# A change to a kernel

A Trainium2 kernel in Tile. Each change is traced through the code before it is run; then its result is given, and at the end why.

## The inputs

From the reference program:

~~~python
D_MODEL = 1024
BATCH = 1
SEQ = 512
DEPTH = 2
GRID_W = 64
CTX_LEN = 256
HEAD_DIM = 64
ATTN_DIM = D_MODEL // 2
N_Q_HEADS = ATTN_DIM // HEAD_DIM
N_KV_HEADS = N_Q_HEADS // 4
Q_PER_KV = N_Q_HEADS // N_KV_HEADS
KV_DIM = N_KV_HEADS * HEAD_DIM
GMLP_DIM = D_MODEL - ATTN_DIM
GMLP_GROUP_DIM = 128
N_GMLP_GROUPS = GMLP_DIM // GMLP_GROUP_DIM
CHUNK = 128
MIX_DIM = ATTN_DIM + GMLP_DIM
IN_DIM = ATTN_DIM + 2 * KV_DIM + 2 * GMLP_DIM
FF_DIM = 4 * D_MODEL
Q_BLOCK = 128
ROPE_THETA = 10000.0
EPS = 1e-6
N_MOD = 6
kernel_name = "hybrid_gmlp_gqa_prefix_dit"
_drawn_inputs = setup_inputs
def setup_inputs(seed: int = 0) -> dict:
    key = jax.random.key(seed)
    ks = jax.random.split(key, 17)
    f32 = jnp.float32
    nrm = lambda k, shape, s: (jax.random.normal(k, shape, f32) * s)
    gain = lambda k, shape: 1.0 + 0.02 * jax.random.normal(k, shape, f32)
    return {
        "x": nrm(ks[0], (BATCH, SEQ, D_MODEL), 1.0),
        "c": nrm(ks[1], (BATCH, D_MODEL), 1.0),
        "ctx": nrm(ks[2], (BATCH, CTX_LEN, D_MODEL), 1.0),
        "c_ctx": nrm(ks[3], (D_MODEL,), 1.0),
        "w_mod": nrm(ks[4], (DEPTH, D_MODEL, N_MOD * D_MODEL), D_MODEL ** -0.5),
        "b_mod": nrm(ks[5], (DEPTH, N_MOD * D_MODEL), 0.02),
        "norm1_g": gain(ks[6], (DEPTH, D_MODEL)),
        "w_in": nrm(ks[7], (DEPTH, D_MODEL, IN_DIM), D_MODEL ** -0.5),
        "q_norm_g": gain(ks[8], (DEPTH, HEAD_DIM)),
        "k_norm_g": gain(ks[9], (DEPTH, HEAD_DIM)),
        "gmlp_norm_g": gain(ks[10], (DEPTH, GMLP_DIM)),
        "w_spatial": nrm(ks[11], (DEPTH, N_GMLP_GROUPS, CHUNK, CHUNK), CHUNK ** -0.5),
        "b_spatial": gain(ks[12], (DEPTH, N_GMLP_GROUPS, CHUNK)),
        "w_out": nrm(ks[13], (DEPTH, MIX_DIM, D_MODEL), MIX_DIM ** -0.5),
        "norm2_g": gain(ks[14], (DEPTH, D_MODEL)),
        "w_ff1": nrm(ks[15], (DEPTH, D_MODEL, FF_DIM), D_MODEL ** -0.5),
        "w_ff2": nrm(ks[16], (DEPTH, FF_DIM, D_MODEL), FF_DIM ** -0.5),
    }
def setup_inputs(seed=0):
    import zlib
    import numpy as np
    out = dict(_drawn_inputs(seed))
    spreads = {}
    factors = {'ctx': 3.367,
     'norm1_g': 4.145,
     'q_norm_g': 8.0,
     'k_norm_g': 8.0,
     'gmlp_norm_g': 7.095,
     'b_spatial': 7.271,
     'norm2_g': 2.863}
    for name, (base, spread) in spreads.items():
        noise = np.random.default_rng([zlib.crc32(name.encode()), seed]).standard_normal(out[name].shape)
        drawn = base * np.exp(spread * noise) if base else spread * noise
        out[name] = __import__('jax').numpy.asarray(drawn.astype(out[name].dtype))
    for name, factor in factors.items():
        out[name] = (out[name] * factor).astype(out[name].dtype)
    return out
~~~

## The kernel

This version passes the check below. Parts that the changes do not touch are left out, as marked.

~~~python
from contextlib import ExitStack, nullcontext
import numpy as np
import concourse.bass as bass
import concourse.tile as tile
from concourse import mybir
from concourse._compat import with_exitstack
F32 = mybir.dt.float32
F32R = mybir.dt.float32r
I32 = mybir.dt.int32
AF = mybir.ActivationFunctionType
ALU = mybir.AluOpType
AX = mybir.AxisListType
D = 1024
KT = 8
SEQ = 512
CTX = 256
T = SEQ + CTX
DEPTH = 2
HD = 64
EPS = 1e-6
GELU_A = 0.044715
GELU_S = GELU_A * float(np.sqrt(2.0 / np.pi))
PK1 = {"c": (0, 8), "cc": (8, 16), "bmod": (16, 112), "ng": (112, 144), "gn": (144, 152), "ident": (152, 280), "sel": (280, 312)}
PK2 = {"qg": (0, 64), "kg": (64, 128), "bs": (128, 640)}
PAR = {"KF": 1, "XO": 1, "MS": 3, "KB": 6, "S0": 200.0, "S2": 1.0, "BK": 1, "CS": 0, "S1": 2400.0, "NS": 2, "CX": 0,
       "FM0": 'DA', "FM1": '', "FC": 7, "MP": [0, 1], "YC": [0, 1], "YK": [0], "RM": {}, "WP": ['out1', 'out0'],
# ... lines 27 to 33 stand in the diff
    return lambda: left.pop()() if left else None
class Flow:
    def __init__(self):
        self.vt = 0.0
        self.todo = []
        self.n = 0
        self.fillers = []
        self.busy = False
    def defer(self, delay, fn):
        self.n += 1
        self.todo.append((self.vt + delay, self.n, fn))
        self.todo.sort(key=lambda e: e[:2])
    def tick(self, ns=0.0):
        self.vt += ns
        if self.busy:
            return
        self.busy = True
        while self.todo and self.todo[0][0] <= self.vt:
            self.todo.pop(0)[2]()
        self.busy = False
    def fill(self, until):
        while self.vt < until:
# ... lines 56 to 58 left out
            else:
                try:
                    if next(self.fillers[0]) == "wait":
# ... lines 62 to 70 left out
    def step(self):
        while self.fillers:
            try:
                if next(self.fillers[0]) != "wait":
# ... lines 75 to 86 left out
EARLY = [f"A{i}" for i in range(7, 3, -1)] + [f"B{i}" for i in range(7)] + ["C0", "C1"] + [f"A{i}" for i in range(7, 3, -1)]
PLAN = (("w0", "w1", "x0", "kv", "A0", "u2", "A1", "A2", "u3", "x1", "B0", "B1", "B2"),
        ("u0", "u3", "A0", "A1", "kv", "u1", "u2", "B0", "B1"))
def block_order():
# ... lines 91 to 93 left out
    for l in range(DEPTH):
# ... lines 95 to 98 left out
        for s in PLAN[l]:
            if s[0] in "uw":
                o.append(("u", l, int(s[1])))
            elif s in ("A0", "B0"):
                o += tok(l, 3 if s == "A0" else 4)
        o += tok(l, 1) + tok(l, 2)
        if l == 0:
            o += mod(4) + mod(5)
            rest = mod(6) + mod(7) + mod(8) + mod(9) + mod(10) + mod(11)
            n = 0
            for c in FILL0:
                if c == "m":
                    o.append(rest.pop(0))
                else:
                    if n % 4 == 0:
                        o.append(("out", 0, 0, n // 4))
                    n += 1
            o += rest
# ... lines 117 to 129 stand in the diff
    nc = tc.nc
    vec, act, pe, pool_e = nc.vector, nc.scalar, nc.tensor, nc.gpsimd
    fl = Flow()
    const = ctx.enter_context(tc.tile_pool(name="const", bufs=1))
    units = ctx.enter_context(tc.tile_pool(name="units", bufs=1))
    ring = ctx.enter_context(tc.tile_pool(name="ring", bufs=1))
    tmp = ctx.enter_context(tc.tile_pool(name="tmp", bufs=1))
    psum = ctx.enter_context(tc.tile_pool(name="psum", bufs=1, space=bass.MemoryType.PSUM))
    seq = [0]
    def nm(s):
        seq[0] += 1
        return f"{s}_{seq[0]}"
    def unit(tag, shape, dt=F32R):
        return units.tile(shape, dt, tag=tag, name=nm(tag))
    def tw(shape, dt=F32):
        return tmp.tile(shape, dt, tag="w", name=nm("w"), bufs=3)
    def tsm(shape, dt=F32):
        return tmp.tile(shape, dt, tag="s", name=nm("s"), bufs=3)
    def tk(shape, dt=F32R):
        return tmp.tile(shape, dt, tag="k", name=nm("k"), bufs=1)
    def small(n, dt=F32, tag="m", bufs=9):
        return tmp.tile([128, n], dt, tag=tag, name=nm(tag), bufs=bufs)
    def pa():
        return psum.tile([128, 1024], F32, tag="a", name=nm("pa"), bufs=2)
    def pb(shape=(128, 512)):
        return psum.tile(list(shape), F32, tag="b", name=nm("pb"), bufs=2)
    def pt(shape=(128, 512)):
        return psum.tile(list(shape), F32, tag="t", name=nm("pt"), bufs=2)
    def mm(out, a, b, start, stop, n):
        pe.matmul(out, a, b, start=start, stop=stop)
        fl.vt += max(n / 2.4, 113.0) + 3.0
    def split(hi, lo, src, eng=None):
        act.copy(hi, src)
        (eng or vec).tensor_tensor(out=lo, in0=src, in1=hi.bitcast(F32), op=ALU.subtract)
    order = block_order()
    dram = {"mod": w_mod, "tok": w_tok, "u": w_u, "out": w_out, "ff1": w_ff1, "ff2": w_ff2}
    state = {"pos": 0, "live": 0, "freed": 0}
    ready = []
    RING = 4
    held = []
    def convert():
# ... lines 171 to 183 stand in the diff
            early = EARLY[state["pos"]] if state["pos"] < len(EARLY) else None
            if early:
                raw = unit(early, [128, 1024], F32)
            elif key[0] == "mod":
                raw = ring.tile([128, 1024], F32, tag="hi", name=nm("hi"), bufs=RING)
            else:
                raw = ring.tile([128, 1024], F32, tag="raw", name=nm("raw"), bufs=2)
            nc.sync.dma_start(raw, src)
            if key[0] == "mod":
                ready.append((key, raw, None))
# ... lines 194 to 215 stand in the diff
    def release(n=1):
        state["freed"] += n
        fl.defer(PAR["REL"], settle)
    def rsqrt(v, n):
        yi = small(n, I32)
        vec.tensor_scalar(yi, v.bitcast(I32), -0.5, 1595932665.0, op0=ALU.mult, op1=ALU.add)
        y = yi.bitcast(F32)
        t, r = small(n), small(n)
        vec.tensor_tensor(out=t, in0=y, in1=y, op=ALU.mult)
        vec.scalar_tensor_tensor(out=t, in0=t, scalar=-0.703952253, in1=v, op0=ALU.mult, op1=ALU.mult)
        vec.scalar_tensor_tensor(out=y, in0=t, scalar=1.681914091, in1=y, op0=ALU.add, op1=ALU.mult)
        vec.tensor_tensor(out=t, in0=y, in1=y, op=ALU.mult)
        vec.tensor_tensor(out=r, in0=t, in1=v, op=ALU.mult)
        vec.tensor_scalar(t, r, 0.375, -1.25, op0=ALU.mult, op1=ALU.add)
        vec.tensor_tensor(out=t, in0=t, in1=r, op=ALU.mult)
        vec.scalar_tensor_tensor(out=y, in0=t, scalar=1.875, in1=y, op0=ALU.add, op1=ALU.mult)
        return y
    c1 = const.tile([128, 312], F32, name="c1")
    nc.sync.dma_start(c1, pk1)
    P1 = lambda k: c1[:, PK1[k][0]:PK1[k][1]]
    ident = P1("ident")
    ones = const.tile([128, 128], F32, name="ones")
    pool_e.memset(ones, 1.0)
    X = [unit(f"X{i}", [128, 2, T], F32) for i in range(4)]
    for i in range(4):
        nc.sync.dma_start(X[i][:, :, 0:SEQ], xT[i][:, :, 0:SEQ])
    xk = lambda k: X[k // 2][:, k % 2, :]
    sc = const.tile([128, 8, 2], F32, name="silu")
    cin = c1[:, 0:16].rearrange("p (c k) -> p k c", c=2)
# ... lines 245 to 251 stand in the diff
    def mod_chunk(l, j, lag=1200.0):
        ps = pb()
        ns = PAR["NS"] if j < 4 else 4
        rows = ns * 32
        for kb in range(4):
            w = take("mod", l, j, kb)[0]
            for k2 in range(2):
                k = kb * 2 + k2
                q = (k % ns) * 32
                pe.matmul(ps[q:q + 32, :], S32[:, k, :], w[:, k2 * 512:(k2 + 1) * 512], start=k < ns, stop=k >= KT - ns)
            fl.vt += 490.0
            if l or j > 3:
                release()
            if kb < 3:
                yield
        tr = (tw if l == 0 and j < 4 else tsm)([128, 512])
        vec.transpose(tr[0:rows], ps[0:rows])
        def fin():
            p4 = pt((128, 4, 2))
            for a in range(4):
                pe.matmul(p4[a * 32:a * 32 + 32], P1("sel")[0:rows], tr[0:rows].rearrange("p (m a i) -> p a m i", m=4, a=4)[:, a, :, 0:2], start=True, stop=True)
# ... lines 273 to 278 left out
    def mod_wide(l):
        raw = tk([128, 2, 512], F32)
# ... lines 281 to 316 left out
    def mod_store(l, j, src):
        b0 = PK1["bmod"][0] + l * 48 + j * 4
        vec.tensor_tensor(out=modT[l][:, j * 4:j * 4 + 4, :], in0=src, in1=c1[:, b0:b0 + 4].unsqueeze(2).broadcast_to([128, 4, 2]), op=ALU.add)
        if j // 2 in (1, 4):
            w, k0 = (0 if j // 2 == 1 else 1), (j % 2) * 4
# ... lines 322 to 331 left out
        for _ in gen:
            fl.tick()
    class Norm:
# ... lines 335 to 338 left out
        def step(self, k):
            off, n = self.off, self.n
# ... lines 341 to 345 left out
            sq = (tw if self is cx and PAR['SQ'] else tsm)([128, n])
# ... lines 347 to 349 left out
        def sums(self, *others):
            every = (self,) + others
            ps = pt()
# ... lines 353 to 371 left out
        def apply(self, h, ks=range(KT), between=None):
            l, w, off, n, cond = self.l, self.w, self.off, self.n, self.cond
            B = lambda k: modT[l][:, w * 24 + k, cond:cond + 1]
            def low(k, t):
                (pool_e if k % 2 < PAR['LP'].get('%d%d%d' % (l, w, off // 256), 0) else vec).scalar_tensor_tensor(out=h[k][:, 1, off:off + n], in0=t, scalar=B(k), in1=h[k][:, 0, off:off + n].bitcast(F32), op0=ALU.add, op1=ALU.subtract)
            last = None
            for k in ks:
# ... lines 379 to 383 left out
                last = (k, t)
# ... lines 385 to 395 left out
    class TokProj:
# ... lines 397 to 401 left out
        def passes(self, k):
            if k // 4 not in self.wb:
                self.wb[k // 4] = take(*self.key, k // 4)
            hi, lo = self.wb[k // 4]
# ... lines 406 to 408 left out
        def bank(self, tp):
            ps = (pt if self.early else pb)((128, 2, 256))
            self.left -= 1
            for t in range(2):
                ts = slice((tp * 2 + t) * 128, (tp * 2 + t + 1) * 128)
                for k in range(KT):
                    for i, (a, b) in enumerate(self.passes(k)(ts)):
                        mm(ps[:, t, :], a, b, k == 0 and i == 0, k == KT - 1 and i == 2, 256)
                    if k % 4 == 3:
                        if self.left == 0 and t == 1:
                            release()
                        fl.tick()
            self.sink(tp, ps)
            fl.tick()
        def wide(self, ks=range(KT)):
            if 0 in ks:
                self.left -= 2
                self.ps = [pa().rearrange("p (t n) -> p t n", t=2) for _ in range(2)]
            for k in ks:
                for t in range(4):
                    ts = slice(t * 128, t * 128 + 128)
                    for i, (a, b) in enumerate(self.passes(k)(ts)):
                        mm(self.ps[t // 2][:, t % 2, 0:256], a, b, k == 0 and i == 0, k == KT - 1 and i == 2, 256)
                fl.tick()
            if KT - 1 in ks:
                for tp in range(2):
                    self.sink(tp, self.ps[tp][:, :, 0:256])
    DENSE = {0: ((0, 384), (384, 384)), 1: ((0, 512),)}
    def fm_mms(dst, pairs, off, n):
        tot, i = 3 * len(pairs), 0
        for whi, wlo, rhi, rlo in pairs:
            for a, b in ((whi, rhi), (whi, rlo), (wlo, rhi)):
                mm(dst, a, b[:, off:off + n], i == 0, i == tot - 1, n)
                i += 1
    def w8(wb, R):
        whi, wlo = wb
        return [(whi[:, k * 128:k * 128 + 128], wlo[:, k * 128:k * 128 + 128], R[k][:, 0, :], R[k][:, 1, :]) for k in range(KT)]
    def w4(wb, m, R):
        whi, wlo = wb
# ... lines 448 to 459 stand in the diff
            for hf in range(2):
                gb = lambda a: g[:, a, :].unsqueeze(1).broadcast_to([128, 4, 32])
                vec.tensor_tensor(out=G[:, i, 0, :, hf * 32:hf * 32 + 32], in0=cs[:, 0], in1=gb(hf), op=ALU.mult)
# ... lines 463 to 469 stand in the diff
        g0 = PK1["gn"][0] + l * 4
        vec.tensor_scalar_mul(gnh, c1[:, g0:g0 + 4], 0.5)
        return P2, G, ws, gnh
    def layer(l, h, nxt, K, kv=None, kv0=0):
        last = l == DEPTH - 1
        TQ = SEQ if last else T
        NP = TQ // 256
        dense = DENSE[l]
        nd, dn = len(dense), dense[0][1]
        P2, G, ws, gnh = K
        kA = unit("B0", [128, 2, T])
        kB = unit("B1", [128, 2, T])
        V = unit("B2", [128, 6, 2, 128])
        Q = []
        def qk(ps4, tp, nh, which):
            sq = tsm([128, 2, nh, 64])
            act.activation(sq, ps4, AF.Square)
            ss = small(2 * nh)
            vec.tensor_reduce(out=ss.rearrange("p (a b) -> p a b", b=nh), in_=sq, axis=AX.X, op=ALU.add)
            t1 = tw([128, 2, nh, 64])
# ... lines 490 to 554 left out
        U = [unit(f"C{i}", [128, 2, T], F32) for i in range(2)]
        def gelu2(dst, src, shape):
# ... lines 557 to 560 left out
            if dst is None:
                dst = t
# ... lines 563 to 565 left out
        def u_part(m, part):
            off, n = ((0, SEQ), (SEQ, CTX))[part]
            if part == 0:
                upart[m] = take("u", l, m)
            ps = (pt if PAR["BK"] == 2 and m and not part else pb)()[:, 0:n]
# ... lines 571 to 575 left out
        def u_tile(m):
            wb = take("u", l, m)
            ps = pb() if nd == 1 and m < 2 else pa()
# ... lines 579 to 585 left out
        def sink_g(gp):
            def f(tp, ps):
                v = gelu2(None, ps.rearrange("p t n -> p (t n)"), [128, 512])
                st = small(24, tag="bn", bufs=2).rearrange("p (a b) -> p a b", b=6)
# ... lines 590 to 622 left out
        with region('proj%d' % l):
            gproj = {}
            for s in PLAN[l]:
# ... lines 626 to 631 left out
                else:
                    gp = "AB".index(s[0])
                    if s[1] == "0":
                        gproj[gp] = TokProj(l, 3 + gp, h, NP, sink_g(gp))
                    gproj[gp].bank(int(s[1]))
        with region('q%d' % l):
            for g in range(2):
                qp = TokProj(l, 1 + g, h, NP, sink_q(g))
                for tp in range(NP):
                    qp.bank(tp)
        GM = []
        def make_gm():
            for g in range(4):
                gm = unit(f"A{g}", [128, 2, T])
                src = U[g // 2][:, g % 2, 0:TQ]
                act.copy(gm[:, 0, 0:TQ], src)
                (pool_e if g > 1 else vec).tensor_tensor(out=gm[:, 1, 0:TQ], in0=src, in1=gm[:, 0, 0:TQ].bitcast(F32), op=ALU.subtract)
                GM.append(gm)
        def gate(i, m, off, n, src):
            for a, b, cond in ((0, SEQ, 0), (SEQ, T, 1)):
                s, e = max(a, off), min(b, off + n)
                if s < e:
                    xs = xk(m)[:, s:e]
                    vec.scalar_tensor_tensor(out=xs, in0=src[:, s - off:e - off], scalar=modT[l][:, i * 8 + m, cond:cond + 1], in1=xs, op0=ALU.mult, op1=ALU.add)
        def proj4(keys, R, i, passes, bank, post=None, gates=None):
            wbs = {}
            for pi, parts in enumerate(passes):
                while gates and not gates[pi]():
                    yield "wait"
                for m in range(8):
                    if m // 2 not in wbs:
                        wbs[m // 2] = take(*keys, m // 2)
                    for q, (off, n) in enumerate(parts):
                        if bank == "b":
                            dst = pb()[:, 0:n]
                        else:
                            if q == 0:
                                banks = [pb(), pt()] if m % 3 == 2 else (lambda p: [p[:, 0:512], p[:, 512:1024]])(pa())
                            dst = banks[q][:, 0:n]
                        fm_mms(dst, w4(wbs[m // 2], m, R), off, n)
                        gate(i, m, off, n, dst)
                        if pi == len(passes) - 1 and q == len(parts) - 1 and m % 2:
                            release()
                        if post:
                            post(m, off)
                        yield
        done = [0, 0]
        def attn_tile(j, blk, hh, qt, st):
            kvh = j // 2
            ctxq = blk == 2
            koff, nk = (SEQ, CTX) if ctxq else (0, T)
            nkt = nk // 128
            qs = slice(blk * 256 + qt * 128, blk * 256 + qt * 128 + 128)
            ps = pa()
            for o in range(0, nk, 512):
                n = min(512, nk - o)
                for i, kk in enumerate((kA, kB)):
                    mm(ps[:, o:o + n], Q[j][:, hh, qs], kk[:, kvh, koff + o:koff + o + n], i == 0, i == 1, n)
            nmx = small(1)
            vec.tensor_reduce(out=nmx, in_=ps[:, 0:nk], axis=AX.X, op=ALU.max, negate=True)
            p = tw([128, nk])
            sm = small(1)
            act.activation(p, ps[:, 0:nk], AF.Exp, bias=nmx, accum_out=sm)
            rv = small(1)
            vec.reciprocal(rv, sm)
            if hh == 0:
                st["rc", qt] = small(128, tag="rc", bufs=4)
            pool_e.tensor_copy(st["rc", qt][:, hh * 64:hh * 64 + 64], rv.broadcast_to([128, 64]))
            def second():
                if qt == 0:
                    st[hh] = (unit(f"A{4 + 2 * hh}", [128, nkt, 256]), unit(f"A{5 + 2 * hh}", [128, nkt, 256]))
                pth, ptl = st[hh]
                d = slice(qt * 128, qt * 128 + 128)
                step = min(3, nkt)
                for k0 in range(0, nkt, step):
                    tp_ = pt()
                    for kt in range(k0, k0 + step):
                        pe.transpose(tp_[:, (kt - k0) * 128:(kt - k0) * 128 + 128], p[:, kt * 128:kt * 128 + 128], ident)
                    src = tp_[:, 0:step * 128].rearrange("p (a b) -> p a b", b=128)
                    act.copy(pth[:, k0:k0 + step, d], src)
                    vec.tensor_tensor(out=ptl[:, k0:k0 + step, d], in0=src, in1=pth[:, k0:k0 + step, d].bitcast(F32), op=ALU.subtract)
                fl.vt += 110.0 * nkt
                if qt == 1:
# ... lines 715 to 722 stand in the diff
                for kt in range(nkt):
                    for s in (pth, ptl):
                        mm(o[:, 0:256], V[:, koff // 128 + kt, kvh, :], s[:, kt, :], n == 0, n == 2 * nkt - 1, 256)
                        n += 1
                if hh == 1:
# ... lines 728 to 734 stand in the diff
                    vec.tensor_tensor(out=mix, in0=o[:, 256:512], in1=mix, op=ALU.mult)
                    b = slice(blk * 256, blk * 256 + 256)
                    split(Q[j][:, 0, b], Q[j][:, 1, b], mix, pool_e if l in PAR['QP'] else vec)
                    done[ctxq] += 1
            fl.defer(PAR["T%d" % l] if not ctxq else PAR["TC"], second)
        def attention(blks, period):
            goal = fl.vt
            for j in range(4):
                for f in turns[0:3 + NP * (1 + j // 2)]:
                    f()
                for blk in blks:
                    st = {}
                    for hh in range(2):
                        for qt in range(2):
                            attn_tile(j, blk, hh, qt, st)
                            fl.tick()
                            if last:
                                goal += period
                                fl.fill(goal)
# ... lines 754 to 769 left out
        if last:
            order2 = ((0, 256, 0), (256, 256, 0))
            gates = [lambda: done[0] == 8] * 2
        else:
            order2 = ((512, 256, 1), (0, 512, 0))
            gates = [lambda: done[1] == 4, lambda: done[0] == 8]
        n2 = {p[0]: Norm(l, 1, *p) for p in order2}
        h2, held = [], []
        def finish2(nr):
            if not h2:
                h2.extend(unit(f"A{k}", [128, 2, T]) for k in range(8))
            nr.finish_later(h2)
        def outpost(m, off):
            nr = n2[off]
            nr.step(m)
            if m == 7:
                if done[0] == 8:
                    finish2(nr)
                else:
                    held.append(nr)
        fl.fillers = [gm_out(), proj4(("out", l, 1), Q, 2, [[p[0:2]] for p in order2], "b", outpost, gates)]
        with region('att%d' % l):
            if not last:
                fl.fillers = [mods((4, 5)), mixed(fl.fillers[0], mods((6, 7, 8, 9, 10, 11))), fl.fillers[1]]
                attention((2,), PAR["PC"])
            attention((0, 1), PAR["P%d" % l])
        with region('aend%d' % l):
            while done[0] < 8:
                fl.fill(fl.vt + 500.0)
# ... lines 799 to 806 stand in the diff
            act.activation(r, src, AF.Relu)
            hi = hd[:, 0, off:off + n]
            lo = hd[:, 1, off:off + n]
            if len(src.shape) == 3:
                hi, lo = (a.rearrange("p (a b) -> p a b", a=src.shape[1]) for a in (hi, lo))
            act.activation(hi, r, AF.Square)
# ... lines 813 to 856 stand in the diff
                if wide is not None:
# ... lines 858 to 867 stand in the diff
                    post = lambda m, off: nc.sync.dma_start(outT[m], xk(m)[:, 0:SEQ])
                elif end:
                    more(96)
                    n1 = {p[0]: Norm(1, 0, *p) for p in ((0, 512, 0), (512, 256, 1))}
                    passes = [[(0, 512)], [(512, 256)]]
                    def post(m, off):
                        nr = n1[off]
                        nr.step(m)
                        if m == 7:
                            if not nxt:
                                nxt.extend(unit(f"A{k}", [128, 2, T]) for k in range(8))
                            nr.finish_later(nxt, None if off == 0 else PAR["NC"])
                for n, _ in enumerate(proj4(("ff2", l, ch), R, 5, passes, "b" if end else "a", post)):
                    fl.tick()
# ... lines 882 to 890 stand in the diff
            with tc.manual_schedule(engines=eng):
                steady(range(PAR["FC"]))
            with region('ffz%d' % l):
                steady(range(PAR["FC"], 8))
        else:
            steady(range(8))
    def start():
        nonlocal held
        for k in range(KT):
# ... lines 900 to 905 left out
        fl.tick(PAR["S2"])
        lat.apply(h0, range(4))
        kv0.passes(0)
        run(mod_chunk(0, 1, PAR["S1"]))
        for k in range(KT if PAR['CL'] == 0 else 0):
# ... lines 911 to 942 left out
    held = None
    cx.bcast()
    cx.apply(h0)
    h1, K1 = [], []
# ... lines 947 to 949 left out
def _layout(x, c, ctx, c_ctx, w_mod, b_mod, norm1_g, w_in, q_norm_g, k_norm_g, gmlp_norm_g, w_spatial, b_spatial,
            w_out, norm2_g, w_ff1, w_ff2):
    A = lambda a: np.asarray(a)
    C = np.ascontiguousarray
    f = np.float32
    L = DEPTH
    o = {}
    xt = np.concatenate([A(x)[0].T, A(ctx)[0].T], axis=1)
    o["xT"] = C(xt.reshape(4, 2, 128, T).transpose(0, 2, 1, 3))
    col = lambda v: A(v).reshape(-1, 128).T
    ng = np.stack([A(norm1_g), A(norm2_g)], 1)
    o["pk1"] = C(np.concatenate([col(A(c)[0]), col(c_ctx), col(b_mod), col(ng), col(gmlp_norm_g), np.eye(128, dtype=f), np.tile(np.eye(32, dtype=f), (4, 1))], axis=1))
    perm = np.arange(64).reshape(2, 2, 16).transpose(1, 0, 2).reshape(64)
    rows = lambda a: np.broadcast_to(a[:, None, :], (L, 128, a.shape[-1]))
    o["pk2"] = C(np.concatenate([rows(A(q_norm_g)[:, perm]), rows(A(k_norm_g)[:, perm]), rows(A(b_spatial).reshape(L, 512))], axis=2))
# ... lines 965 to 967 left out
    ang = np.stack([r[:, None] * inv, cl[:, None] * inv], axis=1).astype(f).reshape(4, 128, 32)
    o["rope"] = C(np.stack([np.cos(ang), np.sin(ang)]).astype(f).transpose(2, 0, 1, 3))
    o["wsT"] = C(A(w_spatial).transpose(0, 3, 1, 2).reshape(L, 128, 512))
    o["w_mod"] = C(A(w_mod).reshape(L, 4, 2, 128, 12, 512).transpose(0, 4, 1, 3, 2, 5).reshape(L, 12, 4, 128, 1024))
    w = A(w_in)
    wq = w[:, :, 0:512].reshape(L, D, 8, 64)[..., perm].reshape(L, D, 512)
    wk = w[:, :, 512:640].reshape(L, D, 2, 64)[..., perm].reshape(L, D, 128)
    wt = np.concatenate([wk, w[:, :, 640:768], wq, w[:, :, 1280:1792]], axis=2)
    o["w_tok"] = C(wt.reshape(L, 2, 4, 128, 5, 256).transpose(0, 4, 1, 3, 2, 5).reshape(L, 5, 2, 128, 1024))
    o["w_u"] = C(w[:, :, 768:1280].reshape(L, 8, 128, 4, 128).transpose(0, 3, 2, 1, 4).reshape(L, 4, 128, 1024))
# ... lines 978 to 989 stand in the diff
        a = lay[name]
        arrays[f"in_{name}"] = a
        args.append(nc.dram_tensor(f"in_{name}", a.shape, mybir.dt.from_np(a.dtype), kind="ExternalInput").ap())
    out = nc.dram_tensor("out_T", (8, 128, SEQ), F32, kind="ExternalOutput").ap()
    with tile.TileContext(nc) as tc:
        trunk(tc, *args, out)
    r = _run(nc, [arrays], core_ids=[0])
    o = np.asarray(r.results[0]["out_T"]).reshape(D, SEQ)
    return np.ascontiguousarray(o.T)[None]
~~~

## The check

Each version is built for the chip and then run in the instruction-level simulator with its race detector on. The run must end, and the outputs must be finite and agree with the reference within bounds. A version can fail by a data race, a semaphore race, a deadlock, NaN or inf, wrong values, a read of memory that it has not written, or a refusal by the build. The simulator fills memory that was never written with NaN and refuses most reads of bytes that still belong to an earlier tile. Tile gives a tile its slot at its first write; tiles of one tag take their slots in the order in which the code first writes them, while other ready work may be reordered; a deadlock over slots is found when the kernel is built.

## Change 1, to the kernel above

~~~diff
--- before.py
+++ after.py
@@ -27,7 +27,7 @@
        "QP": [1], "R1": [1], "R2": [1], "SK": [0], "VG": [], "VL": [0], "LP": {}, "SQ": 0, "CL": 0, "MQ": 0,
        "FG0": [[0, 1], [2, 3]], "FG1": [[0, 1], [2], [3]], "QK0": 10000.0, "QK1": 9300.0, "TURN0": 3600.0,
        "TURN1": 5800.0, "G0": 13600.0, "G1": 22100.0, "T0": 6600.0, "T1": 7000.0, "TC": 1000.0, "PV0": 3100.0,
-       "PV1": 9800.0, "NC": 21600.0, "REL": 4100.0, "NP": 14, "P0": 1600.0, "P1": 3400.0, "PC": 1300.0,
+       "PV1": 9800.0, "NC": 21600.0, "REL": 4100.0, "SW": 9000.0, "NP": 14, "P0": 1600.0, "P1": 3400.0, "PC": 1300.0,
        "N001": 3500.0, "N010": 1800.0, "N011": 2000.0, "N101": 2600.0, "N110": 2000.0, "N111": 3900.0}
 def once(fn):
     left = [fn]
@@ -117,13 +117,13 @@
         else:
             o += [("out", l, 0, nb) for nb in range(4)]
         o += [("out", l, 1, nb) for nb in range(4)]
-        o += [("ff1", l, m) for m in range(4)]
+        o += [("ff1", l, m) for m in (0, 16, 1, 17)]
         for ch in range(8):
             if ch < 7:
-                o.append(("ff1", l, ch * 4 + 4))
+                o.append(("pair", l, 2 * ch + 2))
             o += [("ff2", l, ch, nb) for nb in range(4)]
             if ch < 7:
-                o += [("ff1", l, ch * 4 + 4 + i) for i in range(1, 4)]
+                o.append(("pair", l, 2 * ch + 3))
     return o
 @with_exitstack
 def trunk(ctx: ExitStack, tc: tile.TileContext, xT, pk1, pk2, rope, wsT, w_mod, w_tok, w_u, w_out, w_ff1, w_ff2, outT):
@@ -171,13 +171,19 @@
         if held:
             split(*held.pop(0))
     def pump():
-        while state["live"] < RING and state["pos"] < len(order):
+        while state["pos"] < len(order):
             key = order[state["pos"]]
             if key == ("ctx",):
                 for i in range(4):
                     nc.sync.dma_start(X[i][:, :, SEQ:T], xT[i][:, :, SEQ:T])
                 state["pos"] += 1
                 continue
+            if key[0] == "pair":
+                if not pump_pair(key):
+                    return
+                continue
+            if state["live"] >= RING:
+                return
             src = dram[key[0]]
             for i in key[1:]:
                 src = src[i]
@@ -194,22 +200,64 @@
                 state["pos"] += 1
                 state["live"] += early is None
                 continue
-            hi = ring.tile([128, 1024], F32R, tag="hi", name=nm("hi"), bufs=RING)
-            lo = ring.tile([128, 1024], F32R, tag="lo", name=nm("lo"), bufs=RING)
+            hi, lo = slot()
             if held is None:
                 split(hi, lo, raw, pool_e if "%s%d" % key[:2] in PAR["WP"] else vec)
             else:
                 held.append((hi, lo, raw))
             ready.append((key, hi, lo))
             state["pos"] += 1
-            state["live"] += 1
+    def slot():
+        state["live"] += 1
+        return (ring.tile([128, 1024], F32R, tag=t, name=nm(t), bufs=RING) for t in ("hi", "lo"))
+    half = {"raw": None, "next": 0.0, "busy": False}
+    def pump_pair(key):
+        _, l, p = key
+        if half["raw"] is None:
+            if state["live"] + 1 > RING or half["busy"]:
+                return False
+            raws = []
+            for m in (p, p + 16):
+                raw = ring.tile([128, 1024], F32, tag="raw", name=nm("raw"), bufs=2)
+                nc.sync.dma_start(raw, w_ff1[l, m])
+                raws.append(raw)
+            ra, rb = raws
+            hi, lo = slot()
+            split(hi, lo, ra)
+            qh, ql = (ring.tile([128, 512], F32R, tag=t, name=nm(t), bufs=1) for t in ("qh", "ql"))
+            split(qh, ql, rb[:, 512:1024])
+            half["busy"] = True
+            a11, a12, a21, a22 = ra[:, 0:512], ra[:, 512:1024], rb[:, 0:512], rb[:, 512:1024]
+            tt = pool_e.tensor_tensor
+            tt(out=a11, in0=a11, in1=a21, op=ALU.subtract)
+            tt(out=a21, in0=a21, in1=a22, op=ALU.add)
+            tt(out=a22, in0=a22, in1=a11, op=ALU.subtract)
+            tt(out=a12, in0=a12, in1=a22, op=ALU.subtract)
+            half["raw"] = (raws, (hi, lo), (qh, ql))
+            half["next"] = fl.vt + PAR["SW"]
+            fl.defer(PAR["SW"], pump)
+        if fl.vt < half["next"] and not half.get("force"):
+            return False
+        if state["live"] + 2 > RING:
+            return False
+        (ra, rb), al, q = half["raw"]
+        be = tuple(slot())
+        split(*be, rb)
+        ga = tuple(slot())
+        split(*ga, ra)
+        half["raw"] = None
+        state["pos"] += 1
+        ready.append((key, (al, q), (be, ga)))
+        return True
     def settle():
         state["live"] -= state["freed"]
         state["freed"] = 0
         pump()
     def take(*key):
         if not ready:
+            half["force"] = True
             settle()
+            half["force"] = False
         k, hi, lo = ready.pop(0)
         assert k == key, (k, key)
         return hi, lo
@@ -245,7 +293,7 @@
     act.activation(sc, cin, AF.Tanh, scale=0.5)
     vec.scalar_tensor_tensor(out=sc, in0=sc, scalar=1.0, in1=cin, op0=ALU.add, op1=ALU.mult)
     vec.tensor_scalar_mul(sc, sc, 0.5)
-    S32 = const.tile([128, 8, 32], F32, name="S32")
+    S32 = unit("H0", [128, 8, 32], F32)
     vec.tensor_copy(S32.rearrange("p k (r c) -> p k r c", c=2), sc.unsqueeze(2).broadcast_to([128, 8, 16, 2]))
     modT = [const.tile([128, 48, 2], F32, name=f"modT{l}") for l in range(DEPTH)]
     Amod = [[const.tile([128, 8, 2], F32, name=f"A{l}{w}") for w in range(2)] for l in range(DEPTH)]
@@ -448,12 +496,13 @@
         o = (m % 2) * 128
         return [(whi[:, k * 256 + o:k * 256 + o + 128], wlo[:, k * 256 + o:k * 256 + o + 128], R[k][:, 0, :], R[k][:, 1, :]) for k in range(4)]
     def consts(l):
-        k2 = const.tile([128, 640], F32, tag="k2", name=nm("k2"))
+        kg = unit("H2", [128, 1664], F32)
+        k2 = kg[:, 0:640]
         nc.scalar.dma_start(k2, pk2[l])
         P2 = lambda k: k2[:, PK2[k][0]:PK2[k][1]]
         cs = tw([128, 2, 4, 32])
         nc.scalar.dma_start(cs, rope)
-        G = const.tile([128, 2, 2, 4, 64], F32, tag="G", name=nm("G"))
+        G = kg[:, 640:1664].rearrange("p (a b t d) -> p a b t d", a=2, b=2, t=4)
         for i, nme, s in ((0, "qg", HD ** -0.5), (1, "kg", 1.0)):
             g = P2(nme).rearrange("p (a b) -> p a b", a=2)
             vec.tensor_scalar_mul(g, g, s)
@@ -463,7 +512,7 @@
                 vec.scalar_tensor_tensor(out=G[:, i, 1, :, hf * 32:hf * 32 + 32], in0=cs[:, 1], scalar=(-1.0, 1.0)[hf], in1=gb(1 - hf), op0=ALU.mult, op1=ALU.mult)
         wr = ring.tile([128, 512], F32, tag="raw", name=nm("raw"), bufs=2)
         nc.sync.dma_start(wr, wsT[l])
-        ws = const.tile([128, 2, 512], F32R, tag="ws", name=nm("ws"))
+        ws = unit("H3", [128, 2, 512])
         split(ws[:, 0, :], ws[:, 1, :], wr)
         vec.tensor_scalar_mul(P2("bs"), P2("bs"), 0.5)
         gnh = const.tile([128, 4], F32, tag="gnh", name=nm("gnh"))
@@ -715,8 +764,8 @@
                     fl.defer(PAR["PV%d" % l], third)
             def third():
                 if hh == 0:
-                    st["mix"] = tmp.tile([128, 256], F32, tag="mix", name=nm("mix"), bufs=1)
-                mix = st["mix"]
+                    st["mix"] = unit("H1", [128, 512], F32)
+                mix = st["mix"][:, 0:256]
                 pth, ptl = st[hh]
                 o = pb()
                 n = 0
@@ -728,7 +777,7 @@
                     for q in range(2):
                         pe.matmul(o[:, 256 + q * 128:384 + q * 128], st["rc", q], ident, start=True, stop=True)
                     fl.vt += 220.0
-                t = tmp.tile([64, 256], F32, tag="pv", name=nm("pv"), bufs=1)
+                t = st["mix"][0:64, 256:512]
                 act.copy(t, o[64:128, 0:256])
                 vec.tensor_tensor(out=mix[hh * 64:hh * 64 + 64, :], in0=o[0:64, 0:256], in1=t, op=ALU.add)
                 if hh == 1:
@@ -799,8 +848,11 @@
             for nr in held:
                 finish2(nr)
             fl.run_fillers()
-        hslots = [f"B{i}" for i in range(7)] + ["C0"]
         H = {}
+        hn = TQ // 2
+        def hidden(m):
+            H[m] = unit(f"H{(m % 2) + m // 16 * 2}", [128, 2, T])
+            return H[m]
         def relu2(m, src, off, n):
             hd = H[m]
             r = tw([128] + list(src.shape[1:]))
@@ -813,44 +865,112 @@
             vec.tensor_tensor(out=r, in0=r, in1=r, op=ALU.mult)
             vec.tensor_tensor(out=lo, in0=r, in1=hi.bitcast(F32), op=ALU.subtract)
         def ff1_first():
-            wbs = [take("ff1", l, m) for m in range(4)]
-            for m in range(4):
-                H[m] = unit(hslots[m], [128, 2, T])
+            ms = (0, 16, 1, 17)
+            wbs = [take("ff1", l, m) for m in ms]
+            for m in ms:
+                hidden(m)
             for pi, (off, n, _) in enumerate(order2):
                 ps = [pa() for _ in range(2)]
                 dst = [ps[m // 2][:, (m % 2) * 512:(m % 2) * 512 + n] for m in range(4)]
                 w = [w8(wbs[m], h2) for m in range(4)]
                 seq_ = [(k, m) for k in range(KT) for m in range(4)]
                 if pi:
-                    seq_ = [(k, m) for ms in PAR["FG%d" % l] for k in range(KT) for m in ms]
+                    factors()
+                    seq_ = [(k, m) for ms_ in PAR["FG%d" % l] for k in range(KT) for m in ms_]
                 for k, m in seq_:
                     whi, wlo, rhi, rlo = w[m][k]
                     for i, (a, b) in enumerate(((whi, rhi), (whi, rlo), (wlo, rhi))):
                         mm(dst[m], a, b[:, off:off + n], k == 0 and i == 0, k == KT - 1 and i == 2, n)
                     if k == KT - 1:
-                        relu2(m, dst[m], off, n)
+                        relu2(ms[m], dst[m], off, n)
                         if pi:
                             release()
                     fl.tick()
                 fl.drain()
-        def ff1(m):
-            wb = take("ff1", l, m)
+        TT = []
+        def factors():
+            for k in range(4):
+                hv = []
+                for kk in (k, k + 4):
+                    v = tw([128, TQ])
+                    pool_e.tensor_tensor(out=v, in0=h2[kk][:, 0, 0:TQ].bitcast(F32), in1=h2[kk][:, 1, 0:TQ].bitcast(F32), op=ALU.add)
+                    hv.append(v)
+                b11, b12, b21, b22 = hv[0][:, 0:hn], hv[0][:, hn:TQ], hv[1][:, 0:hn], hv[1][:, hn:TQ]
+                dst = []
+                for i in range(2):
+                    d = unit((f"B{2 * k + i}" if k < 3 or i == 0 else "C0"), [128, 2, 2, 384])
+                    dst += [d[:, 0], d[:, 1]]
+                t = [None] * 4
+                for i, (x, y) in ((0, (b12, b11)), (2, (b22, b12)), (1, (b22, 0)), (3, (b21, 1))):
+                    t[i] = tsm([128, hn])
+                    vec.tensor_tensor(out=t[i], in0=x, in1=t[y] if isinstance(y, int) else y, op=ALU.subtract)
+                    split(dst[i][:, 0, 0:hn], dst[i][:, 1, 0:hn], t[i])
+                TT.append(dst)
+        def put(m, j, sq):
+            hd = H[m]
+            hi, lo = (hd[:, a, j * hn:(j + 1) * hn] for a in range(2))
+            act.copy(hi, sq)
+            vec.tensor_tensor(out=lo, in0=sq, in1=hi.bitcast(F32), op=ALU.subtract)
+        def sqrelu(t):
+            vec.scalar_tensor_tensor(out=t, in0=t, scalar=0.0, in1=t, op0=ALU.max, op1=ALU.mult)
+            return t
+        def product(dst, w, wo, rhs, first, last_):
+            for k in range(4):
+                whi, wlo = (a[:, wo + k * 128:wo + k * 128 + 128] for a in w)
+                rhi, rlo = rhs(k)
+                for i, (a, b) in enumerate(((whi, rhi), (whi, rlo), (wlo, rhi))):
+                    pe.matmul(dst, a, b, start=first and k == 0 and i == 0, stop=last_ and k == 3 and i == 2, skip_group_check=True)
+                    fl.vt += max(hn / 2.4, 113.0) + 3.0
+            fl.tick()
+        def ff1_pair(p):
+            (al, q), (be, ga) = take("pair", l, p)
+            hidden(p)
+            hidden(p + 16)
+            quad = lambda j, n: lambda k: tuple(h2[j * 4 + k][:, a, n * hn:(n + 1) * hn] for a in range(2))
+            tsum = lambda i: lambda k: tuple(TT[k][i][:, a, 0:hn] for a in range(2))
             ps = pa()
-            H[m] = unit(hslots[m % 8], [128, 2, T])
-            for i, (off, n) in enumerate(dense):
-                fm_mms(ps[:, i * 512:i * 512 + n], w8(wb, h2), off, n)
-                if i == nd - 1:
-                    release()
-                fl.tick()
-                if i == 0:
-                    more()
-            src = ps.rearrange("p (a b) -> p a b", a=2)[:, 0:nd, 0:dn] if nd > 1 else ps[:, 0:dn]
-            relu2(m, src, 0, TQ)
+            A, C = ps[:, 0:hn], ps[:, 512:512 + hn]
+            B, E = pb()[:, 0:hn], pt()[:, 0:hn]
+            cc = tw([128, 2, hn])
+            uu = tw([128, 2, hn])
+            c1_, c5 = cc[:, 0], cc[:, 1]
+            U2, U3 = uu[:, 0], uu[:, 1]
+            tt = vec.tensor_tensor
+            product(A, al, 0, quad(0, 0), True, True)
+            act.copy(c1_, A)
+            product(E, q, 0, tsum(3), True, True)
+            half["busy"] = False
+            product(C, be, 0, tsum(0), True, True)
+            act.copy(c5, C)
+            more()
+            product(B, be, 512, tsum(1), True, True)
+            release()
+            tt(out=U2, in0=B, in1=c1_, op=ALU.add)
+            product(A, al, 512, quad(1, 0), False, True)
+            release()
+            r = tsm([128, hn])
+            act.activation(r, A, AF.Relu)
+            hd = H[p]
+            act.activation(hd[:, 0, 0:hn], r, AF.Square)
+            tt(out=r, in0=r, in1=r, op=ALU.mult)
+            tt(out=hd[:, 1, 0:hn], in0=r, in1=hd[:, 0, 0:hn].bitcast(F32), op=ALU.subtract)
+            more()
+            product(B, ga, 0, tsum(2), False, True)
+            tt(out=U3, in0=B, in1=c1_, op=ALU.add)
+            t21 = tsm([128, hn])
+            tt(out=t21, in0=E, in1=U3, op=ALU.add)
+            pool_e.tensor_tensor(out=c5, in0=c5, in1=U3, op=ALU.add)
+            put(p + 16, 0, sqrelu(t21))
+            more()
+            product(C, ga, 512, quad(1, 1), False, True)
+            release()
+            tt(out=U2, in0=C, in1=U2, op=ALU.add)
+            put(p, 1, sqrelu(U2))
+            put(p + 16, 1, sqrelu(c5))
+            more()
         fl.drain()
         with region('ff%d' % l):
             ff1_first()
-        if not last:
-            K1.append(consts(l + 1))
         wide = None if last else mod_wide(l + 1)
         def more(n=1):
             for _ in range(n):
@@ -858,10 +978,9 @@
                     next(wide, None)
         def steady(chs):
             for ch in chs:
+                R = [H.pop(m) for m in (2 * ch, 2 * ch + 1, 2 * ch + 16, 2 * ch + 17)]
                 if ch < 7:
-                    ff1(ch * 4 + 4)
-                    more()
-                R = [H.pop(ch * 4 + kk) for kk in range(4)]
+                    ff1_pair(2 * ch + 2)
                 end = ch == 7
                 passes, post = [list(dense)], None
                 if end and last:
@@ -882,9 +1001,9 @@
                     if n % 2 == 1 and not end:
                         more()
                 if not end:
-                    for i in range(1, 4):
-                        ff1(ch * 4 + 4 + i)
-                        more()
+                    ff1_pair(2 * ch + 3)
+                elif not last:
+                    K1.append(consts(l + 1))
         ET = mybir.EngineType
         eng = {"": (), "D": {ET.DVE}, "PD": {ET.PE, ET.DVE}, "P": {ET.PE}, "DQ": {ET.DVE, ET.Pool}, "DA": {ET.DVE, ET.Activation}, "DAG": {ET.DVE, ET.Activation, ET.Pool}, "A": {ET.Activation}, "AG": {ET.Activation, ET.Pool}, "DG": {ET.DVE, ET.Pool}, "G": {ET.Pool}, "PDA":{ET.PE, ET.DVE, ET.Activation}}[PAR["FM%d" % l]]
         if eng:
@@ -978,12 +1097,13 @@
     wo = A(w_out).reshape(L, 2, 4, 128, 4, 256).transpose(0, 1, 4, 3, 2, 5).reshape(L, 2, 4, 128, 1024)
     o["w_out"] = C(wo[:, ::-1])
     o["w_ff1"] = C(A(w_ff1).reshape(L, 8, 128, 32, 128).transpose(0, 3, 2, 1, 4).reshape(L, 32, 128, 1024))
-    o["w_ff2"] = C(A(w_ff2).reshape(L, 8, 4, 128, 4, 256).transpose(0, 1, 4, 3, 2, 5).reshape(L, 8, 4, 128, 1024))
+    hid = [m for ch in range(8) for m in (2 * ch, 2 * ch + 1, 2 * ch + 16, 2 * ch + 17)]
+    o["w_ff2"] = C(A(w_ff2).reshape(L, 32, 128, 4, 256)[:, hid].reshape(L, 8, 4, 128, 4, 256).transpose(0, 1, 4, 3, 2, 5).reshape(L, 8, 4, 128, 1024))
     return o
 def kernel(**inputs):
     import concourse.bacc as _bacc
     from concourse.bass_utils import run_bass_kernel_spmd as _run
-    nc = _bacc.Bacc("TRN2", target_bir_lowering=False, num_devices=1)
+    nc = _bacc.Bacc("TRN2", target_bir_lowering=False, num_devices=1, dynamic_dma_scratch_size=1024)
     lay = _layout(**inputs)
     arrays, args = {}, []
     for name in _ORDER:
~~~

### Trace

1. The hunks in order:
   - `PAR` gains `SW`.
   - `block_order` orders ff1 as tiles 0, 16, 1, 17, then a `pair`, four ff2 blocks and a `pair` for each chunk.
   - `pump` handles pairs. `slot()` hands out `hi`/`lo` (4 each); `pump_pair` uses both `raw` slots and the new `qh`/`ql` (1 each).
   - `take` sets a force flag.
   - `S32` moves to tag H0, `k2` and `G` to H2, `ws` to H3, and `mix` with the `pv` scratch to H1.
   - `hidden` replaces the eight hidden slots with tags H0 to H3. `factors` writes B0..B6 and C0.
   - `ff1_pair` uses one `pa` (two banks), one `pb` and one `pt`.
   - `consts(l+1)` moves to chunk 7. `steady` pops R first and calls `ff1_pair` around ff2.
   - `w_ff2` is permuted, and the DMA scratch becomes 1024.

2. Weight sums. With original quadrants, the Pool operations give `a11 = A11-A21` (S3), `a21 = A21+A22` (S1), `a22 = A22-S3` (S2) and `a12 = A12-S2` (S4). `al` and `q` are split from the originals earlier in the code, and Tile orders the in-place writes after those reads. `be` is S1|S2 and `ga` is S3|S4.

3. Token factors. `t[0] = b12-b11`, `t[2] = b22-b12`, `t[1] = b22-t[0]`, `t[3] = b21-t[1]`. Writing T1 to T4 for the usual factors, `t[3]` is -T4. In the pair:
   - A is A11·b11, then adds A12·b21: C11.
   - B is S2·T2, then adds S3·T3, and with `c1_` gives U3.
   - E is -A22·T4, so `t21 = E+U3` is C21.
   - C is S1·T1, then adds S4·b22, and with U2 gives C12.
   - `c5+U3` is C22.

   The algebra holds. With hn 384 or 256, each `quad` and `tsum` slice stays inside its tile.

4. Do the reopened PSUM groups lose their sums? A starts at column 0 and C at 512, separate 2 KiB banks; B and E have their own. The Trainium skill's PSUM page says that a matmul without the first flag adds where `has_written` is set, and that engine accesses do not change the bits. No other group starts in those banks in between, so the resumed products add.

5. Are the Pool operands legal? The new Pool operations read `raw`, `h2`, `c5` and `U3`, all in SBUF. Vector instructions such as `tt(out=U3, in0=B, in1=c1_)` have one PSUM input each. `t = st["mix"][0:64, 256:512]` is written by `act.copy` before it is read.

6. Weight ring. A pair first takes one `hi`/`lo` slot, then two more, so three are live of RING=4. `pump` returns while a pair is half done, so no other streamed weight needs `raw` meanwhile. The last pair is number 15, with rows 15 and 31. The host list `hid` is (2ch, 2ch+1, 2ch+16, 2ch+17), matching R.

7. Hidden slots, first trip. `hidden(m)` names `H{(m % 2) + m // 16 * 2}`. In `ff1_first`, m=0 is H0, 16 is H2, 1 is H1, 17 is H3. `unit` allocates from `units`, opened with `bufs=1`, and passes no other count. All four slots are full.
   At ch=0, R is those four tiles. Then `ff1_pair(2)` calls `hidden(2)`, which is 2%2 + 0, so H0, and `hidden(18)`, which is 0 + 2, so H2. The first write to the new H0 is `act.activation(hd[:, 0, 0:hn], r, AF.Square)`. The old H0 and H2 are R[0] and R[2], read by `proj4(("ff2", l, ch), R, ...)` later in the code. Popping the dictionary ends no read. A tile is released only after all its accessors, so the new H0 waits for every ff2 matmul of chunk 0 that reads R[0].
   The replaced code put m=4 in `hslots[4]` while R lay in slots 0 to 3, so it had no such wait.

8. Could the ff2 matmuls run ahead and free H0? Layer 0 has `"FM0": 'DA'` and `"FC": 7`, so chunks 0 to 6 run under `manual_schedule` for Vector and Activation, which keeps code order there. PE is outside that set and may run ahead, given weights and PSUM.
   Each ff2 m needs both parts of `dense`: m=0 and m=1 take the two `pa` slots, m=2 takes `pb` and `pt`, m=3 takes `pa` again. That slot is emptied by `gate`, a Vector instruction coming after the pair's `tt(out=hd[:, 1, 0:hn], ... in1=hd[:, 0, 0:hn] ...)` in code order. That instruction reads what the blocked Activation Square writes.

9. The cycle: Square into new H0 waits for the release of old H0. The release waits for the ff2 matmuls of m=3 to 7, which read R[0] through `w4`. Those wait for PSUM slots freed by `gate`. `gate` waits behind the Vector low-part write, and that waits for Square. Two `pa` slots, two `pb` and two `pt` cannot hold eight m of two parts, so every such schedule closes it.

10. Does a middle or last trip differ? At ch=3, R holds 6, 7, 22, 23 and the pair is 8, 24: H0 and H2 again. At ch=6 the pair is 14, 30, the same tags. Pair 2ch+3 comes after ff2, so H1 and H3 are free in time. Layer 1 has `"FM1": ''`, so reordering might help there, but layer 0 comes first.

11. Other sharing. `S32` at H0 must have its last read before `mix` and hidden users need theirs; its readers are not traced here, so nothing is concluded. For space, k2, G, ws, S32, mix and pv give up about 16.5 KiB less their replacements, the scratch shrinks, and three 6 KiB slots, one of 6.5 KiB (H2, for `kg`) and 4 KiB of `qh`/`ql` are added; the full total cannot be formed from the printed lines.

12. Weighing: the arithmetic, PSUM groups and ring close. The H0 reuse ahead of the ff2 reads forms a cycle under the fixed Vector and Activation order of layer 0. The forecast is a slot deadlock found when the kernel is built, before any value is compared.

Verdict before the run: it deadlocks (chance of passing: 5 in 100).

### Result

The version deadlocked.

~~~text
DeadlockException: Deadlock detected!
Tile pa_1022_5079 (needed by I-5080, InstMatmult from kernel.py::159) is waiting for a slot of tag 'a' of pool 'psum' (bufs=2); all of that tag's slots are held by pa_1016_5038, pa_993_4881.
Tile H0_991_4879 (needed by I-4964, InstActivation from kernel.py::954) is waiting for a slot of tag 'H0' of pool 'units' (bufs=1); all of that tag's slots are held by H0_930_4519.
Tile raw_1017_5052 (needed by I-5053, InstDMACopy from kernel.py::197) is waiting for a slot of tag 'raw' of pool 'ring' (bufs=2); all of that tag's slots are held by raw_1008_5012, raw_1011_5018.
If the tiles on a line above must be live at the same time, raise bufs= for their tag or give some of them another tag.
  line 1114, in kernel: with tile.TileContext(nc) as tc:
~~~

## Trying a fix

Steps 7 to 9 found it: H0_991 is the new H0, its Activation I-4964 waits on H0_930, old R[0]; pa_993 is the pair's, and pa_1016 needs the blocked `gate`. The pair must follow ff2 in `steady` and `block_order`; six slots would cost 12 KiB.

~~~diff
--- before.py
+++ after.py
@@ -120,9 +120,7 @@
         o += [("ff1", l, m) for m in (0, 16, 1, 17)]
         for ch in range(8):
-            if ch < 7:
-                o.append(("pair", l, 2 * ch + 2))
             o += [("ff2", l, ch, nb) for nb in range(4)]
             if ch < 7:
-                o.append(("pair", l, 2 * ch + 3))
+                o += [("pair", l, 2 * ch + 2), ("pair", l, 2 * ch + 3)]
     return o
 @with_exitstack
@@ -980,6 +978,4 @@
             for ch in chs:
                 R = [H.pop(m) for m in (2 * ch, 2 * ch + 1, 2 * ch + 16, 2 * ch + 17)]
-                if ch < 7:
-                    ff1_pair(2 * ch + 2)
                 end = ch == 7
                 passes, post = [list(dense)], None
@@ -1002,4 +998,5 @@
                         more()
                 if not end:
+                    ff1_pair(2 * ch + 2)
                     ff1_pair(2 * ch + 3)
                 elif not last:
~~~

Every read of R now precedes the writes that reuse H0 to H3, so the Vector and Activation order no longer blocks `gate`. The stream matches the takes: three ring slots serve a pair, and `busy` holds the next pair until `qh` and `ql` are read. No tile is added. Risks are left-out users of `w` during `more`, the unprinted space total, and numeric bounds that the deadlock hid. A pass is more likely than not. Chance of passing: 72 in 100.

The patched version passed the check.

The run confirms that, with both pairs after ff2, the version builds and passes the race and value checks; it was not run on a chip. The patch gives up the pair placed ahead of ff2 in chunks 0 to 6. The risk over left-out users of `w` rested on unprinted lines and did not show. The hunks in `block_order` and `steady` belong together: `take` asserts that each block comes in the order in which it is asked for.

## Why change 1 failed

The rule is Tile's: a tile gets its slot at its first write, and the old tile frees it after all its accessors. Popping R from the dictionary frees nothing. Before the change, eight entries of `hslots` protected these lines: four held R while the next chunk's first tile went to a fifth. H0 to H3, with `bufs=1`, leave no spare slot, so the code order of ff2 and pair has to provide that protection.

On a chip. The build stops while the instructions are being ordered, so no program exists and nothing reaches a chip.

The trace in hindsight. Steps 7 to 9 decided it.

Step 8 is false in "m=0 and m=1 take the two `pa` slots": the message lists two holders, and one is likely the pair's own A/C tile, so ff2 stops likely at m=1. Step 9's "m=3 to 7" is then likely m=1 to 7.

Step 11 is false in "about 16.5 KiB": S32 1, k2 2.5, G 4, ws 4, mix 1 and pv 1 make 13.5 KiB. It is also false where it makes the last read of `S32` a condition for `mix`: `S32` has tag H0 and `mix` has H1, so only the hidden tiles in H0 wait for it. The patched version adds no tile and passed, so the space suffices. Step 1 is false in "a `pair` for each chunk": chunk 7 has four ff2 blocks and no `pair`. Step 10's remark that reordering "might help" layer 1 is a guess; no run tested it with the failing order.

To carry over. When a change cuts the slots of a tag or moves a tile's allocation ahead of a consumer, check that every read of the slot's old tile is traced before the new first write. If it is not, follow what the engines with fixed order would wait for, and count the PSUM slots already held by the block being moved.
